# Start of the first FFN: interleaved first weights, PE warm-up, k-outer first four products, and deferred operand splits before the seven-product loop

A Trainium2 kernel in Tile, reviewed for correctness before it was run.

## The reference

~~~python
import math
import jax, jax.numpy as jnp
from jax import lax
import numpy as np
D_MODEL = 1024
BATCH = 1
SEQ = 512
DEPTH = 1
HEAD_DIM = 64
NSA_HEADS = D_MODEL // 2 // HEAD_DIM
NSA_KV_GROUPS = 2
CMP_BLOCK = 32
CMP_STRIDE = 16
CMP_HIDDEN = 256
SEL_BLOCK = 64
SEL_TOPN = 16
NSA_WINDOW = 512
SWA_HEADS = D_MODEL // 2 // HEAD_DIM
SWA_KV_HEADS = 2
SWA_WINDOW = 128
REL_BUCKETS = 32
REL_MAX_DIST = 128
MEM_LEN = 256
XATTN_HEADS = 4
XATTN_HEAD_DIM = D_MODEL // XATTN_HEADS
D_FF = ((8 * D_MODEL // 3 + 127) // 128) * 128
NSA_WIDTH = NSA_HEADS * HEAD_DIM
NSA_KV_WIDTH = NSA_KV_GROUPS * HEAD_DIM
SWA_WIDTH = SWA_HEADS * HEAD_DIM
SWA_KV_WIDTH = SWA_KV_HEADS * HEAD_DIM
IN_WIDTH = NSA_WIDTH + 6 * NSA_KV_WIDTH + 3 * NSA_HEADS + SWA_WIDTH + 2 * SWA_KV_WIDTH + 2 * D_MODEL
Q_BLOCK = 128
EPS = 1e-6
NEG_INF = -1e30
FORCE = 1e4
kernel_name = 'hybrid_nsa_swa_sink_macaron_layer'
def rms_norm(x, g):
    xf = x.astype(jnp.float32)
    y = xf * lax.rsqrt(jnp.mean(xf * xf, axis=-1, keepdims=True) + EPS)
    return (y * g.astype(jnp.float32)).astype(x.dtype)
def swiglu(h, w_gate, w_up, w_down):
    return (jax.nn.silu(h @ w_gate) * (h @ w_up)) @ w_down
def rel_bucket(dist):
    dist = jnp.maximum(dist, 0)
    max_exact = REL_BUCKETS // 2
    d = jnp.maximum(dist, 1).astype(jnp.float32)
    large = max_exact + (jnp.log(d / max_exact) / math.log(REL_MAX_DIST / max_exact)
                         * (REL_BUCKETS - max_exact)).astype(jnp.int32)
    large = jnp.minimum(large, REL_BUCKETS - 1)
    return jnp.where(dist < max_exact, dist, large)
def masked_softmax(logits, mask):
    logits = jnp.where(mask, logits.astype(jnp.float32), NEG_INF)
    p = jax.nn.softmax(logits, axis=-1)
    return jnp.where(mask, p, 0.0)
def sink_softmax(logits, mask, sinks):
    logits = jnp.where(mask, logits.astype(jnp.float32), NEG_INF)
    sink = jnp.broadcast_to(sinks.astype(jnp.float32), logits.shape[:-1] + (1,))
    p = jax.nn.softmax(jnp.concatenate([logits, sink], axis=-1), axis=-1)[..., :-1]
    return jnp.where(mask, p, 0.0)
def token_mixing(h, w_in, cmp_pe_k, cmp_w1_k, cmp_w2_k, cmp_pe_v, cmp_w1_v, cmp_w2_v,
                 attn_sinks, rel_bias, w_up_a, w_up_b, w_out):
    B, S, _ = h.shape
    G, HPG = NSA_KV_GROUPS, NSA_HEADS // NSA_KV_GROUPS
    KB, HPB = SWA_KV_HEADS, SWA_HEADS // SWA_KV_HEADS
    sizes = [NSA_WIDTH] + [NSA_KV_WIDTH] * 6 + [3 * NSA_HEADS, SWA_WIDTH, SWA_KV_WIDTH, SWA_KV_WIDTH,
                                               D_MODEL, D_MODEL]
    splits = [int(s) for s in np.cumsum(sizes)[:-1]]
    proj = h @ w_in
    (q_a, k_c, v_c, k_s, v_s, k_w, v_w, g_nsa, q_b, k_b, v_b, gate_a, gate_b) = jnp.split(proj, splits, axis=-1)
    scale = HEAD_DIM ** -0.5
    q_a = q_a.reshape(B, S, G, HPG, HEAD_DIM) * scale
    k_c, v_c, k_s, v_s, k_w, v_w = [a.reshape(B, S, G, HEAD_DIM) for a in (k_c, v_c, k_s, v_s, k_w, v_w)]
    g_nsa = jax.nn.sigmoid(g_nsa).reshape(B, S, 3, G, HPG)
    q_b = q_b.reshape(B, S, KB, HPB, HEAD_DIM) * scale
    k_b = k_b.reshape(B, S, KB, HEAD_DIM)
    v_b = v_b.reshape(B, S, KB, HEAD_DIM)
    n_cmp = (S - CMP_BLOCK) // CMP_STRIDE + 1
    cmp_start = jnp.arange(n_cmp) * CMP_STRIDE
    cmp_end = cmp_start + CMP_BLOCK - 1
    tok = cmp_start[:, None] + jnp.arange(CMP_BLOCK)[None, :]
    def compress(a, pe, w1, w2):
        blocks = a[:, tok] + pe[None, None, :, None, :]
        flat = blocks.transpose(0, 1, 3, 2, 4).reshape(B, n_cmp, G, CMP_BLOCK * HEAD_DIM)
        return jax.nn.gelu(flat @ w1) @ w2
    kc = compress(k_c, cmp_pe_k, cmp_w1_k, cmp_w2_k)
    vc = compress(v_c, cmp_pe_v, cmp_w1_v, cmp_w2_v)
    n_sel = S // SEL_BLOCK
    top_n = min(SEL_TOPN, n_sel)
    sel_start = jnp.arange(n_sel) * SEL_BLOCK
    ov = (jnp.minimum(cmp_start[:, None] + CMP_BLOCK, sel_start[None, :] + SEL_BLOCK)
          - jnp.maximum(cmp_start[:, None], sel_start[None, :]))
    overlap = (jnp.maximum(ov, 0) / CMP_BLOCK).astype(jnp.float32)
    ks_blk = k_s.reshape(B, n_sel, SEL_BLOCK, G, HEAD_DIM)
    vs_blk = v_s.reshape(B, n_sel, SEL_BLOCK, G, HEAD_DIM)
    k_w_pad = jnp.pad(k_w, ((0, 0), (NSA_WINDOW, 0), (0, 0), (0, 0)))
    v_w_pad = jnp.pad(v_w, ((0, 0), (NSA_WINDOW, 0), (0, 0), (0, 0)))
    k_b_pad = jnp.pad(k_b, ((0, 0), (SWA_WINDOW, 0), (0, 0), (0, 0)))
    v_b_pad = jnp.pad(v_b, ((0, 0), (SWA_WINDOW, 0), (0, 0), (0, 0)))
    bias_a = rel_bias[:, :NSA_HEADS].reshape(REL_BUCKETS, G, HPG)
    bias_b = rel_bias[:, NSA_HEADS:].reshape(REL_BUCKETS, KB, HPB)
    sinks = attn_sinks.reshape(KB, HPB, 1)
    b_ix = jnp.arange(B)[:, None, None, None]
    g_ix = jnp.arange(G)[None, None, :, None]
    blk_j = jnp.arange(n_sel)
    def query_block(c):
        s0 = c * Q_BLOCK
        t = s0 + jnp.arange(Q_BLOCK)
        qa = lax.dynamic_slice_in_dim(q_a, s0, Q_BLOCK, axis=1)
        dist_c = t[:, None] - cmp_end[None, :]
        s_c = jnp.einsum('bqghd,bngd->bqghn', qa, kc) + bias_a[rel_bucket(dist_c)].transpose(0, 2, 3, 1)
        p_c = masked_softmax(s_c, (dist_c >= 0)[:, None, None, :])
        o_c = jnp.einsum('bqghn,bngd->bqghd', p_c.astype(vc.dtype), vc)
        imp = jnp.einsum('bqghn,nj->bqgj', p_c, overlap)
        cur = (t // SEL_BLOCK)[:, None]
        forced = (blk_j[None] == 0) | (blk_j[None] == cur) | (blk_j[None] == cur - 1)
        causal = blk_j[None] * SEL_BLOCK <= t[:, None]
        imp = jnp.where(forced[:, None, :], FORCE, jnp.where(causal[:, None, :], imp, -FORCE))
        _, idx = lax.top_k(imp, top_n)
        ks = ks_blk[b_ix, idx, :, g_ix, :].reshape(B, Q_BLOCK, G, top_n * SEL_BLOCK, HEAD_DIM)
        vs = vs_blk[b_ix, idx, :, g_ix, :].reshape(B, Q_BLOCK, G, top_n * SEL_BLOCK, HEAD_DIM)
        kpos = (idx[..., None] * SEL_BLOCK + jnp.arange(SEL_BLOCK)).reshape(B, Q_BLOCK, G, top_n * SEL_BLOCK)
        dist_s = t[None, :, None, None] - kpos
        s_s = (jnp.einsum('bqghd,bqgkd->bqghk', qa, ks)
               + jnp.moveaxis(bias_a[rel_bucket(dist_s), g_ix], -1, 3))
        p_s = masked_softmax(s_s, (dist_s >= 0)[:, :, :, None, :])
        o_s = jnp.einsum('bqghk,bqgkd->bqghd', p_s.astype(vs.dtype), vs)
        kw = lax.dynamic_slice_in_dim(k_w_pad, s0, NSA_WINDOW + Q_BLOCK, axis=1)
        vw = lax.dynamic_slice_in_dim(v_w_pad, s0, NSA_WINDOW + Q_BLOCK, axis=1)
        kwpos = s0 - NSA_WINDOW + jnp.arange(NSA_WINDOW + Q_BLOCK)
        dist_w = t[:, None] - kwpos[None, :]
        mask_w = (dist_w >= 0) & (dist_w < NSA_WINDOW) & (kwpos[None, :] >= 0)
        s_w = jnp.einsum('bqghd,bkgd->bqghk', qa, kw) + bias_a[rel_bucket(dist_w)].transpose(0, 2, 3, 1)
        p_w = masked_softmax(s_w, mask_w[:, None, None, :])
        o_w = jnp.einsum('bqghk,bkgd->bqghd', p_w.astype(vw.dtype), vw)
        g = lax.dynamic_slice_in_dim(g_nsa, s0, Q_BLOCK, axis=1)
        o_a = g[:, :, 0, :, :, None] * o_c + g[:, :, 1, :, :, None] * o_s + g[:, :, 2, :, :, None] * o_w
        qb = lax.dynamic_slice_in_dim(q_b, s0, Q_BLOCK, axis=1)
        kb = lax.dynamic_slice_in_dim(k_b_pad, s0, SWA_WINDOW + Q_BLOCK, axis=1)
        vb = lax.dynamic_slice_in_dim(v_b_pad, s0, SWA_WINDOW + Q_BLOCK, axis=1)
        kbpos = s0 - SWA_WINDOW + jnp.arange(SWA_WINDOW + Q_BLOCK)
        dist_b = t[:, None] - kbpos[None, :]
        mask_b = (dist_b >= 0) & (dist_b < SWA_WINDOW) & (kbpos[None, :] >= 0)
        s_b = jnp.einsum('bqnhd,bjnd->bqnhj', qb, kb) + bias_b[rel_bucket(dist_b)].transpose(0, 2, 3, 1)
        p_b = sink_softmax(s_b, mask_b[:, None, None, :], sinks)
        o_b = jnp.einsum('bqnhj,bjnd->bqnhd', p_b.astype(vb.dtype), vb)
        return o_a.reshape(B, Q_BLOCK, NSA_WIDTH), o_b.reshape(B, Q_BLOCK, SWA_WIDTH)
    o_a, o_b = lax.map(query_block, jnp.arange(S // Q_BLOCK))
    o_a = o_a.transpose(1, 0, 2, 3).reshape(B, S, NSA_WIDTH)
    o_b = o_b.transpose(1, 0, 2, 3).reshape(B, S, SWA_WIDTH)
    merged = jax.nn.sigmoid(gate_a) * (o_a @ w_up_a) + jax.nn.sigmoid(gate_b) * (o_b @ w_up_b)
    return merged @ w_out
def memory_xattn(h, m, w_xq, w_xkv, w_xo):
    B, S, _ = h.shape
    q = (h @ w_xq).reshape(B, S, XATTN_HEADS, XATTN_HEAD_DIM) * XATTN_HEAD_DIM ** -0.5
    k, v = jnp.split(m @ w_xkv, 2, axis=-1)
    k = k.reshape(B, -1, XATTN_HEADS, XATTN_HEAD_DIM)
    v = v.reshape(B, -1, XATTN_HEADS, XATTN_HEAD_DIM)
    p = jax.nn.softmax(jnp.einsum('bshd,bmhd->bhsm', q, k).astype(jnp.float32), axis=-1)
    o = jnp.einsum('bhsm,bmhd->bshd', p.astype(v.dtype), v)
    return o.reshape(B, S, D_MODEL) @ w_xo
def setup_inputs(seed: int = 0) -> dict:
    key = jax.random.key(seed)
    keys = iter(jax.random.split(key, 40))
    def w(shape, fan_in):
        return jax.random.normal(next(keys), shape, jnp.float32) * fan_in ** -0.5
    def gain(n=D_MODEL):
        return 1.0 + 0.01 * jax.random.normal(next(keys), (DEPTH, n), jnp.float32)
    L = DEPTH
    return {
        'x': jax.random.normal(next(keys), (BATCH, SEQ, D_MODEL), jnp.float32),
        'mem': jax.random.normal(next(keys), (BATCH, MEM_LEN, D_MODEL), jnp.float32),
        'norm_ffn1': gain(),
        'w1_gate': w((L, D_MODEL, D_FF), D_MODEL),
        'w1_up': w((L, D_MODEL, D_FF), D_MODEL),
        'w1_down': w((L, D_FF, D_MODEL), D_FF),
        'norm_mix': gain(),
        'w_in': w((L, D_MODEL, IN_WIDTH), D_MODEL),
        'cmp_pe_k': 0.1 * jax.random.normal(next(keys), (L, CMP_BLOCK, HEAD_DIM), jnp.float32),
        'cmp_w1_k': w((L, CMP_BLOCK * HEAD_DIM, CMP_HIDDEN), CMP_BLOCK * HEAD_DIM),
        'cmp_w2_k': w((L, CMP_HIDDEN, HEAD_DIM), CMP_HIDDEN),
        'cmp_pe_v': 0.1 * jax.random.normal(next(keys), (L, CMP_BLOCK, HEAD_DIM), jnp.float32),
        'cmp_w1_v': w((L, CMP_BLOCK * HEAD_DIM, CMP_HIDDEN), CMP_BLOCK * HEAD_DIM),
        'cmp_w2_v': w((L, CMP_HIDDEN, HEAD_DIM), CMP_HIDDEN),
        'attn_sinks': jax.random.normal(next(keys), (L, SWA_HEADS), jnp.float32),
        'rel_bias': 0.5 * jax.random.normal(next(keys), (REL_BUCKETS, NSA_HEADS + SWA_HEADS), jnp.float32),
        'w_up_a': w((L, NSA_WIDTH, D_MODEL), NSA_WIDTH),
        'w_up_b': w((L, SWA_WIDTH, D_MODEL), SWA_WIDTH),
        'w_out': w((L, D_MODEL, D_MODEL), D_MODEL),
        'norm_xattn': gain(),
        'norm_mem': gain(),
        'w_xq': w((L, D_MODEL, D_MODEL), D_MODEL),
        'w_xkv': w((L, D_MODEL, 2 * D_MODEL), D_MODEL),
        'w_xo': w((L, D_MODEL, D_MODEL), D_MODEL),
        'norm_ffn2': gain(),
        'w2_gate': w((L, D_MODEL, D_FF), D_MODEL),
        'w2_up': w((L, D_MODEL, D_FF), D_MODEL),
        'w2_down': w((L, D_FF, D_MODEL), D_FF),
        'norm_final': 1.0 + 0.01 * jax.random.normal(next(keys), (D_MODEL,), jnp.float32),
    }
def reference(x, mem, norm_ffn1, w1_gate, w1_up, w1_down, norm_mix, w_in,
              cmp_pe_k, cmp_w1_k, cmp_w2_k, cmp_pe_v, cmp_w1_v, cmp_w2_v,
              attn_sinks, rel_bias, w_up_a, w_up_b, w_out,
              norm_xattn, norm_mem, w_xq, w_xkv, w_xo,
              norm_ffn2, w2_gate, w2_up, w2_down, norm_final):
    for l in range(DEPTH):
        x = x + 0.5 * swiglu(rms_norm(x, norm_ffn1[l]), w1_gate[l], w1_up[l], w1_down[l])
        x = x + token_mixing(rms_norm(x, norm_mix[l]), w_in[l],
                             cmp_pe_k[l], cmp_w1_k[l], cmp_w2_k[l], cmp_pe_v[l], cmp_w1_v[l], cmp_w2_v[l],
                             attn_sinks[l], rel_bias, w_up_a[l], w_up_b[l], w_out[l])
        x = x + memory_xattn(rms_norm(x, norm_xattn[l]), rms_norm(mem, norm_mem[l]), w_xq[l], w_xkv[l], w_xo[l])
        x = x + 0.5 * swiglu(rms_norm(x, norm_ffn2[l]), w2_gate[l], w2_up[l], w2_down[l])
    return rms_norm(x, norm_final)
_drawn_inputs = setup_inputs
def setup_inputs(seed=0):
    import zlib
    import numpy as np
    out = dict(_drawn_inputs(seed))
    spreads = {}
    factors = {'norm_ffn1': 8.0,
     'norm_mix': 8.0,
     'cmp_pe_k': 8.0,
     'cmp_pe_v': 14.906,
     'attn_sinks': 43.416,
     'norm_xattn': 8.0,
     'norm_mem': 8.0,
     'norm_ffn2': 47.871,
     'norm_final': 29.997}
    for name, (base, spread) in spreads.items():
        noise = np.random.default_rng([zlib.crc32(name.encode()), seed]).standard_normal(out[name].shape)
        drawn = base * np.exp(spread * noise) if base else spread * noise
        out[name] = __import__('jax').numpy.asarray(drawn.astype(out[name].dtype))
    for name, factor in factors.items():
        out[name] = (out[name] * factor).astype(out[name].dtype)
    return out
~~~

## The kernel before

This version passed the check below.

Parts that the change does not touch are left out, as marked.

~~~python
import math
from contextlib import ExitStack, contextmanager
import numpy as np
import concourse.bass as bass
import concourse.tile as tile
from concourse import mybir
from concourse._compat import with_exitstack
F32 = mybir.dt.float32
F32R = mybir.dt.float32r
AF = mybir.ActivationFunctionType
ALU = mybir.AluOpType
AX = mybir.AxisListType
PSUM = bass.MemoryType.PSUM
P = 128
D = 1024
S = 512
KT = D // P
NT = S // P
FF = 2816
FT = FF // P
MEM = 256
MT = MEM // P
NCMP = 31
EPS = 1e-6
NEG = -1e30
BIG = 3.0e38
SA = 912
FA = 1040
FB = 384
VC = 408
DOWN = (8, 8, 6)
OFF = (0, 128, 384, 768)
NB = 46
NE = 23
NSTD = {"1": 6, "2": 4}
PREP = {"1": (1, 3), "2": (0, 1)}
NEARLY = 4
AHEAD = 40
LB = 3
PB = 3
STEP = 512
SCALE_V = (128, 512)
QA = 4
QB0 = 14
QB = 2
UP0 = 2
UPD = 2
WA = 27
SLOT_A = "STSffTSfPSTSfPTffPfP"
SLOT_B = "fSSfTTSfffPP"
GRP = ((0,), (1,), (2, 3))
@with_exitstack
def hybrid_layer(ctx: ExitStack, tc: tile.TileContext, a: dict):
    nc = tc.nc
    class Engine:
# ... lines 56 to 58 left out
        def __getattr__(self, name):
            call = getattr(self.engine, name)
            if not Engine.pinned:
                return call
            return lambda *args, **kw: tc.keep_in_program_order(call(*args, **kw))
    @contextmanager
    def ordered():
        Engine.pinned = True
        yield
        Engine.pinned = False
    V, A, T, SY, G = (Engine(e) for e in (nc.vector, nc.scalar, nc.tensor, nc.sync, nc.gpsimd))
    g = ctx.enter_context(tc.tile_pool(name="g", bufs=1))
    ps = ctx.enter_context(tc.tile_pool(name="ps", bufs=1, space=PSUM))
    def bank(tag):
        n = {"d": 3, "s": 2, "t": 2, "o": 1}[tag]
        return ps.tile([P, 512], F32, tag=tag, name=f"ps_{tag}", bufs=n)
    def f32(ap):
        return ap.bitcast(F32)
    def big(dt, name):
        return g.tile([P, S], dt, tag="B", name=name, bufs=NB)
    def raw_tile():
        return g.tile([P, 1024], F32, tag="wr", name="wr", bufs=3)
    def split(h, l, src):
        A.activation(h, src, AF.Copy)
        V.tensor_sub(l, src, f32(h))
    def wpair():
        return (g.tile([P, 1024], F32R, tag="wh", name="wh", bufs=2),
                g.tile([P, 1024], F32R, tag="wl", name="wl", bufs=2))
    def wload(src, cols=1024, step=STEP):
        raw = raw_tile()
        nc.sync.dma_start(raw[:, :cols], src)
        h, l = wpair()
        with tc.high_priority(offset=AHEAD):
            for c in range(0, cols, step):
                e = min(cols, c + step)
                split(h[:, c:e], l[:, c:e], raw[:, c:e])
        return h, l
    def dense_steps(out, chunks, mh, ml, first=None, step=STEP):
        total = 3 * sum(n for _, n in chunks)
        i = k = 0
        for src, n in chunks:
            h, l = first or wload(src, n * P, step)
            for kk in range(n):
                c = slice(kk * P, (kk + 1) * P)
                for w, m in ((h, mh[k]), (h, ml[k]), (l, mh[k])):
                    yield T.matmul(out, w[:, c], m, start=i == 0, stop=i == total - 1)
                    i += 1
                k += 1
    def dense(*args, **kw):
        for _ in dense_steps(*args, **kw):
            pass
    x = [big(F32, f"x{k}") for k in range(KT)]
    def load_x(k):
        nc.sync.dma_start(x[k], a["x"][k * P:(k + 1) * P, :])
    raw0 = [raw_tile(), raw_tile()]
    src0 = [a["w1_gate"][0], a["w1_up"][0]]
    gains = g.tile([P, 6 * KT], F32, name="gains")
    nc.scalar.dma_start(gains, a["gains"])
    def load_w(i, c0, c1):
        nc.sync.dma_start(raw0[i][:, c0:c1], src0[i][:, c0:c1])
    load_w(0, 0, 256)
    load_x(0)
    load_w(1, 0, 256)
    load_x(1)
    load_w(0, 256, 1024)
    load_x(2)
    load_w(1, 256, 1024)
    for k in range(3, KT):
        load_x(k)
    ident = g.tile([P, P], F32, name="ident")
    nc.gpsimd.dma_start(ident, a["ident"])
    pe = g.tile([P, 64], F32, name="pe")
    sinks = g.tile([P, 8], F32, name="sinks")
    rowm = g.tile([P, 1], F32, name="rowm")
    ones = g.tile([P, 1], F32, name="ones")
    V.memset(ones, 1.0)
    xh = [big(F32R, f"xh{k}") for k in range(KT)]
    xl = [big(F32R, f"xl{k}") for k in range(KT)]
    class Norm:
        def __init__(self, width, tag, nsq=1, tsq=None, tacc=None):
            self.tsq = tsq or ("sq" + tag, nsq)
            self.tacc = tacc or ("acc" + tag, 1)
            self.w = width
            self.n = width // P
            self.tag = tag
            self.acc = None
        def feed(self, pool, src):
            sq = pool.tile([P, self.w], F32, tag=self.tsq[0], name="sq", bufs=self.tsq[1])
            A.activation(sq[:, :self.w], src, AF.Square)
            if self.acc is None:
                self.acc = pool.tile([P, self.w], F32, tag=self.tacc[0], name="acc", bufs=self.tacc[1])
                V.tensor_copy(self.acc[:, :self.w], sq[:, :self.w])
            else:
                V.tensor_add(self.acc[:, :self.w], self.acc[:, :self.w], sq[:, :self.w])
        def sums(self):
            st = bank("t")
            for j in range(self.n):
                T.matmul(st[:, j:j + 1], self.acc[:, j * P:(j + 1) * P], ones, start=True, stop=True)
            return st
        def sums2(self, more, c0):
            st = bank("t")
            n = more.shape[1] // P
            for i, (src, o) in enumerate(((self.acc, c0), (more, 0))):
                for j in range(n):
                    T.matmul(st[:, j:j + 1], src[:, o + j * P:o + (j + 1) * P], ones,
                             start=i + j == 0, stop=i == 1, skip_group_check=True)
            return st
        def rstd(self, st, n):
            v = g.tile([P, NT], F32, tag="nv", name="nv", bufs=2)[:, :n]
            r = g.tile([P, NT], F32, tag="nr" + self.tag, name="nr", bufs=2)[:, :n]
            e = g.tile([P, NT], F32, tag="ne", name="ne", bufs=2)[:, :n]
            V.tensor_scalar(v, st[:, :n], 1.0 / D, EPS, op0=ALU.mult, op1=ALU.add)
            A.activation(e, v, AF.Sqrt)
            V.reciprocal(r, e)
            V.tensor_mul(e, r, v)
            V.scalar_tensor_tensor(e, e, -0.5, r, op0=ALU.mult, op1=ALU.mult)
            V.scalar_tensor_tensor(r, e, 1.5, r, op0=ALU.add, op1=ALU.mult)
            return r
        def finish(self):
            n = self.n
            r = self.rstd(self.sums(), n)
            bc = bank("t")
            for j in range(n):
                T.matmul(bc[:, j * P:(j + 1) * P], r[:, j:j + 1].to_broadcast([P, P]), ident,
                         start=True, stop=True)
            rb = g.tile([P, S], F32, tag="rb" + self.tag, name="rb", bufs=1)[:, :self.w]
            A.activation(rb, bc[:, :self.w], AF.Copy)
            self.r, self.rb = r, rb
            return self
    def gain(i, k):
        return gains[:, i * KT + k:i * KT + k + 1]
    def scale_split(h, l, src, gcol):
        A.activation(h, src, AF.Copy, scale=gcol)
        V.scalar_tensor_tensor(l, src, gcol, f32(h), op0=ALU.mult, op1=ALU.subtract)
    def ffn(pool, tag, nrm_in, gin, nrm, gi, first=None, hook=None, done=None):
        def ext(name, dt=F32):
            return pool.tile([P, S], dt, tag="E", name=name, bufs=NE)
        wsrc = {"g": a[f"w{tag}_gate"], "u": a[f"w{tag}_up"]}
        act, ah, al = [None] * FT, [None] * FT, [None] * FT
        def act_split(f):
            ah[f], al[f] = (big(F32R, n) if f < 15 else ext(n, F32R) for n in ("ah", "al"))
            split(ah[f], al[f], act[f])
        blk = {n: [None, None] for n in ("b11", "b21", "b22", "n1", "t3", "n2", "t4")}
        nstd = NSTD[tag]
        def halves(t):
            return t.rearrange("p (j c) -> p j c", j=2)
        def prepare(i):
            ys = []
            for z, k0 in (("h", 2 * i), ("l", 2 * i + 4)):
                y = pool.tile([P, 1024], F32, tag=("h2", "h4")[i] + z, name="y", bufs=1)
                for j in range(2):
                    V.scalar_tensor_tensor(y[:, j * S:(j + 1) * S], x[k0 + j], gain(gin, k0 + j), nrm_in.rb,
                                           op0=ALU.mult, op1=ALU.mult)
                ys.append(halves(y))
            yt, yb = ys
            ta, tb_, ba, bb = yt[:, :, :256], yt[:, :, 256:], yb[:, :, :256], yb[:, :, 256:]
            sums = {n: big(F32, n + "s") for n in ("n1", "t3", "n2", "t4")}
            v = {n: halves(t) for n, t in sums.items()}
            V.tensor_sub(v["n1"], ta, tb_)
            V.tensor_sub(v["t3"], bb, tb_)
            V.scalar_tensor_tensor(v["n2"], v["n1"], -1.0, bb, op0=ALU.mult, op1=ALU.subtract)
            V.scalar_tensor_tensor(v["t4"], v["n2"], -1.0, ba, op0=ALU.mult, op1=ALU.subtract)
            for n, src in (("b11", ta), ("b21", ba), ("b22", bb)):
                h, l = big(F32R, n), big(F32R, n)
                A.activation(halves(h), src, AF.Copy)
                V.tensor_sub(halves(l), src, halves(f32(h)))
                blk[n][i] = h, l
            for n in ("t3", "t4", "n2", "n1"):
                h, l = ext(n, F32R), ext(n, F32R)
                split(h, l, sums[n])
                blk[n][i] = h, l
        pairs = [(w, f) for f in range(nstd, FT, 2) for w in "gu"]
        NQ = len(pairs)
        q_ = [dict() for _ in range(NQ)]
        def load(q):
            w, f = pairs[q]
            q_[q]["r1"] = raw_tile()
            SY.dma_start(q_[q]["r1"], wsrc[w][f])
        def load1(q):
            w, f = pairs[q]
            d = q_[q]
            w = wsrc[w]
            d["s"] = pool.tile([P, 1024], F32, tag="S", name="s31", bufs=3)
            s31 = halves(d["s"])
            o = w[f + 1]
            SY.dma_start(s31, bass.AP(o.tensor, o.offset, [[1024, P], [0, 2], [1, 512]]))
            o = w[f]
            G.dma_start(s31, bass.AP(o.tensor, o.offset, [[1024, P], [P * 1024 + 512, 2], [1, 512]]),
                        accum_op=ALU.add)
        def load2(q):
            w, f = pairs[q]
            q_[q]["r2"] = pool.tile([P, 1024], F32, tag="R2", name="r2", bufs=1)
            SY.dma_start(q_[q]["r2"][:, 512:], wsrc[w][f + 1][:, 512:])
        for f in range(nstd):
            pg, pu = bank("d"), bank("d")
            fg, fu = first if first and f == 0 else (None, None)
            dense(pg, [(wsrc["g"][f], KT)], xh, xl, fg, step=1024)
            t1 = ext("t1")
            V.tensor_mul(t1, pg, nrm_in.rb)
            s1 = ext("s1")
            A.activation(s1, t1, AF.Silu)
            V.tensor_mul(s1, s1, nrm_in.rb)
            dense(pu, [(wsrc["u"][f], KT)], xh, xl, fu, step=1024)
            act[f] = big(F32, "act")
            V.tensor_mul(act[f], pu, s1)
            if f == nstd - 3:
                with ordered():
                    load1(0)
            if f in PREP[tag]:
                prepare(PREP[tag].index(f))
            if f == nstd - 2:
                with ordered():
                    load1(1)
                    load1(2)
                    load2(0)
        def hl(tag_, n):
            return tuple(pool.tile([P, n], F32R, tag=tag_ + z, name=tag_ + z, bufs=1) for z in "hl")
        def s2(q):
            d = q_[q]
            d["s2"] = ext("s2")
            V.tensor_add(d["s2"], d["s"][:, 512:], d["r1"][:, :512])
        def s4(q):
            d = q_[q]
            V.tensor_add(d["r2"][:, :512], d["s2"], d["r1"][:, 512:])
        def h1(q):
            d = q_[q]
            d["h1"] = wpair()
            split(*d["h1"], d["r1"])
        def h2(q):
            d = q_[q]
            h, l = d["h2"] = hl("h2", 1024)
            split(h[:, :512], l[:, :512], d["s"][:, :512])
            split(h[:, 512:], l[:, 512:], d["s2"])
        def h3(q):
            d = q_[q]
            d["h3"] = hl("h3", 512)
            split(*d["h3"], d["s"][:, 512:])
        def h4(q):
            d = q_[q]
            d["h4"] = hl("h4", 1024)
            split(*d["h4"], d["r2"])
        def product(out, w, c0, n, start=False):
            i = 0
            for k in range(4):
                c = slice(c0 + k * P, c0 + (k + 1) * P)
                bh, bl = (t[:, k % 2 * 256:k % 2 * 256 + 256] for t in blk[n][k // 2])
                for ww, m in ((w[0], bh), (w[0], bl), (w[1], bh)):
                    T.matmul(out, ww[:, c], m, start=start and i == 0, stop=i == 11, skip_group_check=True)
                    i += 1
        def join_b(q):
            d = q_[q]
            d["c2"] = ext("c2")
            V.tensor_add(d["c2"][:, 256:], d["gb"], d["p7"])
        def join_a(q):
            d = q_[q]
            V.tensor_add(d["c2"][:, :256], d["x"], d["p7"])
            w, f = pairs[q]
            if w == "g":
                d["sg1"] = ext("sg")
                A.activation(d["sg1"], d["c2"], AF.Silu, scale=-1.0)
            else:
                act[f + 1] = big(F32, "act")
                V.scalar_tensor_tensor(act[f + 1], d["c2"], -1.0, q_[q - 1]["sg1"],
                                       op0=ALU.mult, op1=ALU.mult)
        def out_g(q, half):
            d = q_[q]
            w, f = pairs[q]
            c = slice(half * 256, half * 256 + 256)
            g = d["gb" if half else "ga"]
            if w == "g":
                if not half:
                    d["sg0"] = ext("sg")
                A.activation(d["sg0"][:, c], g, AF.Silu)
            else:
                if not half:
                    act[f] = big(F32, "act")
                V.tensor_mul(act[f][:, c], g, q_[q - 1]["sg0"][:, c])
        with ordered():
            load(0)
            load(1)
        for n in "sstt":
            t = bank(n)
            T.matmul(t, xh[0][:, :P], xl[0], start=True, stop=True, skip_group_check=True)
        def chunks(m):
            ch, o = [], 0
            for n in DOWN:
                ch.append((a[f"w{tag}_down"][m][:, o * P:(o + n) * P], n))
                o += n
            return ch
        def down_weights(m, c):
            src, n = chunks(m)[c]
            return wload(src, n * P)
        ahead = []
        def seven():
            h1(0)
            s2(0)
            h2(0)
            early = list(range(NEARLY))
            for q in range(NQ + 1):
                d = q_[q] if q < NQ else None
                e = q_[q - 1] if q else None
                if d:
                    x_, ga, gb = (bank(n)[:, :256] for n in "dst")
                    d["x"], d["ga"], d["gb"] = x_, ga, gb
                    product(x_, d["h1"], 0, "b11", True)
                    A.activation(ga, x_, AF.Copy)
                    h3(q)
                    if q + 3 < NQ:
# ... lines 367 to 371 left out
                    p7 = bank("o")[:, :256]
                    product(p7, d["h2"], 0, "t3", True)
                    t = ext("p7")[:, :256]
                    A.activation(t, p7, AF.Copy)
                    d["p7"] = t
                    if q + 1 < NQ:
                        h1(q + 1)
                if e:
                    join_b(q - 1)
                    product(e["x"], e["h4"], 512, "t4")
                    join_a(q - 1)
                if d:
                    s4(q)
                    product(x_, d["h2"], 512, "n2")
                    A.activation(gb, x_, AF.Copy)
                    if q + 1 < NQ:
                        h2(q + 1)
                    product(ga, d["h1"], 512, "b21")
                    out_g(q, 0)
                if e:
                    product(e["gb"], e["h4"], 0, "b22")
                    out_g(q - 1, 1)
                if q + 1 >= NQ:
                    ahead.append(down_weights(q + 1 - NQ, 0))
                if d:
                    h4(q)
                    if q + 1 < NQ:
                        load2(q + 1)
                    if early:
                        act_split(early.pop(0))
                    product(gb, d["h3"], 0, "n1")
        with ordered():
            seven()
        def finish_m(m, pd):
            V.scalar_tensor_tensor(x[m], pd, 0.5, x[m], op0=ALU.mult, op1=ALU.add)
            if done:
                done(m)
            else:
                nrm.feed(pool, x[m])
        if hook:
            hook(0)
        two = [bank("d"), bank("d")]
        o = 0
        for c, n in enumerate(DOWN):
            ws = [ahead[m] if c == 0 else down_weights(m, c) for m in range(2)]
            for f in range(o, o + n):
                if ah[f] is None:
                    act_split(f)
            for m in range(2):
                h, l = ws[m]
                for kk in range(n):
                    cc = slice(kk * P, (kk + 1) * P)
                    f = o + kk
                    for z, (w, v) in enumerate(((h, ah[f]), (h, al[f]), (l, ah[f]))):
                        T.matmul(two[m], w[:, cc], v, start=f == 0 and z == 0, stop=f == FT - 1 and z == 2)
            o += n
        for m in range(2):
            finish_m(m, two[m])
        for m in range(2, KT):
            if hook:
                hook(m)
            pd = bank("d")
            if done and m == KT - 1:
                for c0 in (0, S // 2):
                    c = slice(c0, c0 + S // 2)
                    dense(pd[:, :S // 2], chunks(m), [t[:, c] for t in ah], [t[:, c] for t in al])
                    V.scalar_tensor_tensor(x[m][:, c], pd[:, :S // 2], 0.5, x[m][:, c], op0=ALU.mult, op1=ALU.add)
                    done(m, c0)
                    pd = bank("d") if c0 == 0 else None
                continue
            dense(pd, chunks(m), ah, al, step=1024)
            finish_m(m, pd)
        if not done:
            for m in range(KT):
                xh[m], xl[m] = big(F32R, f"xh{m}"), big(F32R, f"xl{m}")
                scale_split(xh[m], xl[m], x[m], gain(gi, m))
    fa_d = tc.dram_tile([8, FA], F32, name="fa_d")
    fb_d = tc.dram_tile([8, FB], F32, name="fb_d")
    fa_r = [tc.dram_tile([P, FA], F32, name=f"fa_r{h}") for h in range(8)]
    fb_r = [tc.dram_tile([P, FB], F32, name=f"fb_r{h}") for h in range(8)]
    x_d = tc.dram_tile([KT, P, S], F32, name="x_d")
    with tc.tile_pool(name="f1", bufs=1, reuse_waits="tile") as pool:
        first = [wpair(), wpair()]
        def part(i, c0, c1):
            h, l = first[i]
            split(h[:, c0:c1], l[:, c0:c1], raw0[i][:, c0:c1])
        n1 = Norm(S, "x", tsq=("E", NE), tacc=("E", NE))
        with ordered():
            part(0, 0, 256)
            for k in range(KT + 4):
                if k < KT:
                    scale_split(xh[k], xl[k], x[k], gain(0, k))
                    if k < 3:
                        part(*((1, 0, 256), (0, 256, 1024), (1, 256, 1024))[k])
                if k >= 4:
                    n1.feed(pool, x[k - 4])
        n1.finish()
        tb = {}
        TB = ((0, 1024, "h2h", "h4h"), (1024, FA + FB - 1024, "h2l", "h4l"))
        def tables(m):
            if m == 0:
                tb["rel"] = pool.tile([33, 16], F32, name="rel")
                G.dma_start(tb["rel"], a["rel"])
                G.dma_start(pe, a["pe"])
                G.dma_start(rowm, a["rowm"])
                G.dma_start(sinks, a["sinks"].to_broadcast([P, 8]))
                for c0, n, _, _ in TB:
                    tb[c0] = pool.tile([P, 1024], F32, tag="S", name="oh32", bufs=3)
# ... lines 480 to 483 left out
            rr = pool.tile([P, 16], F32R, name="rr")
            with ordered():
                V.memset(rr.bitcast(F32), 0.0)
                split(rr[:33], rr[64:97], rel)
            for c0, n, t_oh, t_f in TB:
                oh32 = tb[c0]
                oh = pool.tile([P, 1024], F32R, tag=t_oh, name="oh", bufs=1)
                A.activation(oh[:, :n], oh32[:, :n], AF.Copy)
                fab = pool.tile([P, 1024], F32, tag=t_f, name="fab", bufs=1)
                for lo, hi, hs, dst in ((0, FA, slice(0, 8), fa_d), (FA, FA + FB, slice(8, 16), fb_d)):
                    for e0 in range(max(c0, lo), min(c0 + n, hi), 512):
                        e1 = min(e0 + 512, c0 + n, hi)
                        c = slice(e0 - c0, e1 - c0)
                        b = bank("t")
                        T.matmul(b[:8, :e1 - e0], rr[:, hs], oh[:, c], start=True, stop=True)
                        V.tensor_copy(fab[:8, c], b[:8, :e1 - e0])
                        nc.gpsimd.dma_start(dst[:, e0 - lo:e1 - lo], fab[:8, c])
            for r, d, n in ((fa_r, fa_d, FA), (fb_r, fb_d, FB)):
                for j in range(4):
                    for h in (j, 4 + j):
                        nc.gpsimd.dma_start(r[h], d[h:h + 1].to_broadcast([P, n]))
        n2 = Norm(S, "x", tsq=("E", NE), tacc=("E", NE))
        ffn(pool, "1", n1, 0, n2, 1, first, tables)
        for k in range(KT):
            nc.gpsimd.dma_start(x_d[k], x[k])
        n2.finish()
    rb, rs = n2.rb, n2.r
    n3 = Norm(S, "x", tsq=("q32", 1), tacc=("osw", 1))
    with tc.tile_pool(name="mix", bufs=1, reuse_waits="tile") as mp:
        def tmp(tag, n=1, dt=F32):
            return mp.tile([P, S], dt, tag=tag, name=tag, bufs=n)
        def small(name, w=4, n=3):
            return mp.tile([P, w], F32, tag="sm" + name, name=name, bufs=n)
        def ltile():
            return mp.tile([P, 1280], F32, tag="L", name="L", bufs=LB)
        def win(i):
            return [(a["w_in"][i], KT)]
        nsink = mp.tile([P, 8], F32, name="nsink")
        V.tensor_scalar(nsink, sinks, -1.0, None, op0=ALU.mult)
        hr = mp.tile([P, NT], F32, name="hr")
        V.tensor_scalar(hr, rs, 0.5, None, op0=ALU.mult)
        cst = ltile()
        w2k, w2v, zero = cst[:, 64:320], cst[:, 320:448], cst[:, 448:576]
        nc.sync.dma_start(w2k, a["w2k"])
        nc.sync.dma_start(w2v, a["w2v"])
        V.memset(zero, 0.0)
        vcs = [[mp.tile([P, P], F32R, name=f"vcs{gg}{i}") for i in range(2)] for gg in range(2)]
        fh = [big(F32R, "fh").rearrange("p (j c) -> p j c", c=P) for _ in range(4)]
        fl = [big(F32R, "fl").rearrange("p (j c) -> p j c", c=P) for _ in range(4)]
        def compress_in(kind):
            pj = bank("d")
            dense(pj, win(kind), xh, xl)
            c32 = tmp("q32")
            V.tensor_mul(c32, pj, rb)
            cv = c32.rearrange("p (n s) -> p n s", s=16)
            for b in range(2):
                f = big(F32, "F").rearrange("p (j g n) -> p j g n", g=2, n=32)
                V.memset(f[:, :, :, NCMP:], 0.0)
                for par in range(2):
                    for gg in range(2):
                        src = cv[gg * 64:(gg + 1) * 64, b:b + NCMP, par::2].rearrange("p n j -> p j n")
                        pv = pe[gg * 64:(gg + 1) * 64, kind * 32 + (par != gg) * 16 + b * 8:][:, :8]
                        V.tensor_add(f[par * 64:(par + 1) * 64, :, gg, :NCMP], src,
# ... lines 547 to 596 left out
        def wide(n):
            return mp.tile([P, 544], F32R, tag="kks", name=n, bufs=4)
# ... lines 599 to 632 left out
        gsig = mp.tile([P, 24, NT], F32, name="gsig")
        vst = [mp.tile([P, 6, 2, 64], F32R, name=f"vst{i}") for i in range(NT)]
# ... lines 635 to 662 left out
        def gather(po, o32, gg):
# ... lines 664 to 667 left out
            V.tensor_add(o32[own], po[own], t[own])
        def pvmm(po, cols, w, h, l, src, start=False):
            T.matmul(po[:, cols], w, h[:, src], start=start, stop=False, skip_group_check=True)
            T.matmul(po[:, cols], w, l[:, src], start=False, stop=False, skip_group_check=True)
# ... lines 672 to 681 left out
        def head_a(h, q):
            gg = h // 4
            hd = {}
            def start(br):
                if br:
                    hd["strip"] = mp.tile([P, SA], F32, tag="strA", name="strA", bufs=2)
                    fap = fa_r[h][0, 127:127 + SA]
                    nc.gpsimd.dma_start(hd["strip"], bass.AP(fap.tensor, fap.offset, [[FA - 1, P], [1, SA]]))
                else:
                    hd["lc"] = mp.tile([P, NT, 32], F32, tag="lc", name="lc", bufs=2)
                hd[br] = ltile(), small("ms"), small("ss")
            def cadd(i, src):
                c = 31 + (3 - i) * P
                V.tensor_add(hd["lc"][:, i, :], src, hd["strip"][:, c:c + 497:16])
# ... lines 696 to 722 left out
            def cmp_norm():
# ... lines 724 to 735 left out
                c2 = hd["c2"] = mp.tile([P, 256], F32R, tag="c2", name="c2", bufs=1)
                cz = c2.rearrange("p (a z i) -> p a z i", a=2, z=2)
                split(cz[:, :, 0, :], cz[:, :, 1, :], lc.rearrange("p (a i) n -> p a (i n)", a=2))
            def turn(br, g):
# ... lines 740 to 749 left out
                L = hd[br][0]
# ... lines 751 to 779 left out
        def head_b(h, q):
            gg = h // 4
            hd = {}
            def part(i):
                return hd["L"][:, i * 256 + (P if i == 0 else 0):(i + 1) * 256]
            def start():
                hd["strip"] = mp.tile([P, 256], F32, tag="strB", name="strB", bufs=2)
# ... lines 787 to 837 left out
        gt = {}
        def gate(ab, m):
            pj = bank("d")
            yield from dense_steps(pj, win((13, 21)[ab] + m), xh, xl)
# ... lines 842 to 844 left out
            gt[ab, m] = t
        def up(which, m0, oh, ol, then):
            h, l = wload(a[which][m0 // 2])
            for mm in range(2):
# ... lines 849 to 963 left out
    with tc.tile_pool(name="xa", bufs=1, reuse_waits="tile") as xp:
        def halves(n):
            out = []
            for k in range(0, KT, 2):
# ... lines 968 to 970 left out
        def tmp(tag, n=1, dt=F32):
            return xp.tile([P, S], dt, tag=tag, name=tag, bufs=n)
# ... lines 973 to 1011 left out
        def xscores(hd, q):
            L = xp.tile([P, NT, MEM], F32, tag="xL", name="xL", bufs=2)
            ss = xp.tile([P, NT], F32, tag="xs", name="xs", bufs=2)
            mx = xp.tile([P, NT], F32, tag="xm", name="xm", bufs=2)
# ... lines 1016 to 1026 left out
            r = xp.tile([P, NT], F32, tag="xr", name="xr", bufs=2)
# ... lines 1028 to 1057 left out
        for m in range(KT):
            pj = bank("d")
            dense(pj, [(a["w_xo"][m], KT)], oh, ol)
            V.tensor_add(x[m], pj, x[m])
            scale_split(xh[m], xl[m], x[m], gain(3, m))
            n4.feed(xp, x[m])
        n4.finish()
    n5 = Norm(S, "x", tsq=("E", NE), tacc=("E", NE))
    with tc.tile_pool(name="f2", bufs=1, reuse_waits="tile") as pool:
        gx = []
        halves = [[], []]
        def turn(half, i, ks):
            if len(halves[half]) <= i:
                halves[half].append(bank(("ssot", "ddds")[half][i]))
            for k in ks:
                c = (k - 4 * half) * P
                T.transpose(halves[half][i][:, c:c + P], gx[k][:, i * P:(i + 1) * P], ident)
        def finish(c0):
            c = slice(c0, c0 + S // 2)
            tiles = range(c0 // P, c0 // P + 2)
            m = KT - 1
            sq = pool.tile([P, S], F32, tag="E", name="sq", bufs=NE)[:, :S // 2]
            A.activation(sq, x[m][:, c], AF.Square)
            V.tensor_scalar(gx[m][:, c], x[m][:, c], gain(4, m), None, op0=ALU.mult)
            for i in tiles:
                turn(1, i, range(4, m))
# ... lines 1084 to 1087 left out
            for i in tiles:
                o = pool.tile([P, D], F32, tag="S", name="out", bufs=3)
                rr = r[:, i % 2:i % 2 + 1]
                A.activation(o[:, :512], halves[0][i], AF.Copy, scale=rr)
                V.tensor_scalar(o[:, 512:], halves[1][i], rr, None, op0=ALU.mult)
                if c0:
                    nc.scalar.dma_start(a["out"][i * P:(i + 1) * P, :512], o[:, :512])
                    nc.sync.dma_start(a["out"][i * P:(i + 1) * P, 512:], o[:, 512:])
                else:
                    (nc.sync if i % 2 else nc.scalar).dma_start(a["out"][i * P:(i + 1) * P, :], o)
        def done(m, c0=0):
            if c0 == 0:
                gx.append(big(F32, "gx"))
            if m == KT - 1:
                finish(c0)
                return
            A.activation(gx[m], x[m], AF.Copy, scale=gain(4, m))
            n5.feed(pool, x[m])
            if m == 3:
                for i in range(NT):
                    turn(0, i, range(4))
        ffn(pool, "2", n4, 3, n5, None, done=done)
OUT = (S, D)
def _tiles(w):
    kk, n = w.shape
    return np.ascontiguousarray(
        w.reshape(kk // P, P, n // P, P).transpose(2, 1, 0, 3).reshape(n // P, P, kk))
def _buckets():
    d = np.arange(S)
    dm = np.maximum(d, 1).astype(np.float32)
    large = 16 + (np.log(dm / np.float32(16)) / np.float32(math.log(128 / 16)) * np.float32(16)).astype(np.int32)
    large = np.minimum(large, 31)
    return np.where(d < 16, d, large)
def _onehot(width, top, limit):
    bk = _buckets()
    oh = np.zeros((33, width), np.float32)
    for c in range(width):
        d = top - c
        oh[bk[d] if 0 <= d < limit else 32, c] = 1.0
    return oh
def _layout(inp):
    f = {k: np.asarray(v) for k, v in inp.items()}
    out = {}
    out["x"] = f["x"][0].T
    out["mem"] = f["mem"][0].T
    gl = [f["norm_ffn1"][0], f["norm_mix"][0], f["norm_xattn"][0], f["norm_ffn2"][0], f["norm_final"], f["norm_mem"][0]]
    out["gains"] = np.concatenate([v.reshape(KT, P).T for v in gl], axis=1)
    for t in "12":
        out[f"w{t}_gate"] = _tiles(f[f"w{t}_gate"][0])
        out[f"w{t}_up"] = _tiles(f[f"w{t}_up"][0])
        out[f"w{t}_down"] = _tiles(f[f"w{t}_down"][0])
    w = f["w_in"][0]
    def pair(c0):
        return np.concatenate(
            [w[:, c0 + hd * 64:c0 + hd * 64 + 64] for j in range(4) for hd in (j, 4 + j)], axis=1)
    cols = [w[:, 512:640], w[:, 640:768], w[:, 768:896], w[:, 1024:1152], w[:, 1816:1944],
            pair(0), pair(1304), w[:, 2072:3096], w[:, 3096:4120]]
    out["w_in"] = _tiles(np.concatenate(cols, axis=1))
    vc = np.concatenate([w[:, 896:1024], w[:, 1152:1280], w[:, 1944:2072], w[:, 1280:1304]], axis=1)
    out["vcat"] = vc.reshape(KT, P, VC).transpose(1, 0, 2).reshape(P, KT * VC)
    pes = []
    for n in "kv":
        p = f[f"cmp_pe_{n}"][0].reshape(16, 2, 64)
        pes.append(p.transpose(1, 2, 0).reshape(P, 16))
        pes.append(p[:, ::-1].transpose(1, 2, 0).reshape(P, 16))
    out["pe"] = np.concatenate(pes, axis=1)
    w1 = np.concatenate([f[f"cmp_w1_{n}"][0].reshape(8, 2, P, 256) for n in "kv"], axis=3)
    out["cw1"] = w1.transpose(0, 2, 1, 3).reshape(8, P, 1024)
    k2 = f["cmp_w2_k"][0].reshape(2, P, 64)
    out["w2k"] = np.concatenate([k2, k2], axis=2).transpose(1, 0, 2).reshape(P, 256)
    out["w2v"] = f["cmp_w2_v"][0].reshape(2, P, 64).transpose(1, 0, 2).reshape(P, 128)
    out["sinks"] = f["attn_sinks"].reshape(1, 8)
    out["rel"] = np.concatenate([f["rel_bias"], np.full((1, 16), NEG, np.float32)], axis=0)
    for n, s in (("wua", "w_up_a"), ("wub", "w_up_b")):
        r = f[s][0].reshape(2, 4, 64, D).transpose(1, 0, 2, 3).reshape(S, D)
        t = _tiles(r)
        out[n] = t.reshape(4, 2, P, S).transpose(0, 2, 1, 3).reshape(4, P, 2 * S)
    out["w_out"] = _tiles(f["w_out"][0])
    out["w_xq"] = _tiles(f["w_xq"][0])
    out["w_xo"] = _tiles(f["w_xo"][0])
    kv = f["w_xkv"][0]
    out["w_xk"] = _tiles(kv[:, :D])
    out["w_xv"] = kv[:, D:].reshape(4, 2, P, 2, 512).transpose(3, 0, 2, 1, 4).reshape(2, 4, P, 1024)
    out["ident"] = np.eye(P, dtype=np.float32)
    oh = np.concatenate([_onehot(FA, 511, S), _onehot(FB, 255, 128)], axis=1)
    gap = np.zeros((31, FA + FB), np.float32)
    out["oh"] = np.concatenate([oh, gap, oh, gap], axis=0)
    out["rowm"] = (np.arange(P) >= 31).astype(np.float32).reshape(P, 1)
    return {k: np.ascontiguousarray(v) for k, v in out.items()}
def kernel(**inputs):
    import concourse.bacc as _bacc
# ... lines 1179 to 1182 left out
    for name, v in _layout(inputs).items():
        arrays[f"in_{name}_dram"] = v
        aps[name] = nc.dram_tensor(f"in_{name}_dram", v.shape, F32, kind="ExternalInput").ap()
    aps["out"] = nc.dram_tensor("out_0_dram", OUT, F32, kind="ExternalOutput").ap()
    with _tile.TileContext(nc) as tc:
        hybrid_layer(tc, aps)
    r = _run(nc, [arrays], core_ids=[0])
    return r.results[0]["out_0_dram"].reshape(1, S, D)
~~~

## The change

The change shortens the time before the tensor engine does dense work. The first two gate and two up tiles of FFN 1 come from a new host array, `w1_first`. They are multiplied k by k into four PSUM banks as each slice of `x` arrives, after nine matmuls on zeros that wake the PE clock. In both FFNs, most operand splits of the second `prepare` call are put off until the first product that needs them, and the first `h1` split is cut in two so that the loop starts sooner.

~~~diff
--- before.py
+++ after.py
@@ -32,10 +32,11 @@
 OFF = (0, 128, 384, 768)
 NB = 46
 NE = 23
 NSTD = {"1": 6, "2": 4}
-PREP = {"1": (1, 3), "2": (0, 1)}
+PREP = {"1": (2, 4), "2": (0, 1)}
 NEARLY = 4
+WARM = 9
 AHEAD = 40
 LB = 3
 PB = 3
 STEP = 512
@@ -92,13 +93,13 @@
             for c in range(0, cols, step):
                 e = min(cols, c + step)
                 split(h[:, c:e], l[:, c:e], raw[:, c:e])
         return h, l
-    def dense_steps(out, chunks, mh, ml, first=None, step=STEP):
+    def dense_steps(out, chunks, mh, ml, step=STEP):
         total = 3 * sum(n for _, n in chunks)
         i = k = 0
         for src, n in chunks:
-            h, l = first or wload(src, n * P, step)
+            h, l = wload(src, n * P, step)
             for kk in range(n):
                 c = slice(kk * P, (kk + 1) * P)
                 for w, m in ((h, mh[k]), (h, ml[k]), (l, mh[k])):
                     yield T.matmul(out, w[:, c], m, start=i == 0, stop=i == total - 1)
@@ -109,23 +110,23 @@
             pass
     x = [big(F32, f"x{k}") for k in range(KT)]
     def load_x(k):
         nc.sync.dma_start(x[k], a["x"][k * P:(k + 1) * P, :])
-    raw0 = [raw_tile(), raw_tile()]
-    src0 = [a["w1_gate"][0], a["w1_up"][0]]
+    raw0 = []
     gains = g.tile([P, 6 * KT], F32, name="gains")
     nc.scalar.dma_start(gains, a["gains"])
-    def load_w(i, c0, c1):
-        nc.sync.dma_start(raw0[i][:, c0:c1], src0[i][:, c0:c1])
-    load_w(0, 0, 256)
+    def load_w(i, c0=0, c1=1024):
+        if c0 == 0:
+            raw0.append(raw_tile())
+        nc.sync.dma_start(raw0[i][:, c0:c1], a["w1_first"][i][:, c0:c1])
+    load_w(0, 0, 512)
     load_x(0)
-    load_w(1, 0, 256)
+    load_w(0, 512, 1024)
     load_x(1)
-    load_w(0, 256, 1024)
-    load_x(2)
-    load_w(1, 256, 1024)
-    for k in range(3, KT):
-        load_x(k)
+    for i in range(1, 4):
+        load_w(i)
+        load_x(2 * i)
+        load_x(2 * i + 1)
     ident = g.tile([P, P], F32, name="ident")
     nc.gpsimd.dma_start(ident, a["ident"])
     pe = g.tile([P, 64], F32, name="pe")
     sinks = g.tile([P, 8], F32, name="sinks")
@@ -198,8 +199,9 @@
         def act_split(f):
             ah[f], al[f] = (big(F32R, n) if f < 15 else ext(n, F32R) for n in ("ah", "al"))
             split(ah[f], al[f], act[f])
         blk = {n: [None, None] for n in ("b11", "b21", "b22", "n1", "t3", "n2", "t4")}
+        late = {}
         nstd = NSTD[tag]
         def halves(t):
             return t.rearrange("p (j c) -> p j c", j=2)
         def prepare(i):
@@ -217,17 +219,22 @@
             V.tensor_sub(v["n1"], ta, tb_)
             V.tensor_sub(v["t3"], bb, tb_)
             V.scalar_tensor_tensor(v["n2"], v["n1"], -1.0, bb, op0=ALU.mult, op1=ALU.subtract)
             V.scalar_tensor_tensor(v["t4"], v["n2"], -1.0, ba, op0=ALU.mult, op1=ALU.subtract)
-            for n, src in (("b11", ta), ("b21", ba), ("b22", bb)):
-                h, l = big(F32R, n), big(F32R, n)
-                A.activation(halves(h), src, AF.Copy)
-                V.tensor_sub(halves(l), src, halves(f32(h)))
+            raw = {"b11": ta, "b21": ba, "b22": bb}
+            def block(n):
+                if n in raw:
+                    h, l = big(F32R, n), big(F32R, n)
+                    split(halves(h), halves(l), raw[n])
+                else:
+                    h, l = ext(n, F32R), ext(n, F32R)
+                    split(h, l, sums[n])
                 blk[n][i] = h, l
-            for n in ("t3", "t4", "n2", "n1"):
-                h, l = ext(n, F32R), ext(n, F32R)
-                split(h, l, sums[n])
-                blk[n][i] = h, l
+            for n in blk:
+                if i == 0 or n in ("b11", "t3"):
+                    block(n)
+                else:
+                    late[n] = block
         pairs = [(w, f) for f in range(nstd, FT, 2) for w in "gu"]
         NQ = len(pairs)
         q_ = [dict() for _ in range(NQ)]
         def load(q):
@@ -249,17 +256,20 @@
             w, f = pairs[q]
             q_[q]["r2"] = pool.tile([P, 1024], F32, tag="R2", name="r2", bufs=1)
             SY.dma_start(q_[q]["r2"][:, 512:], wsrc[w][f + 1][:, 512:])
         for f in range(nstd):
-            pg, pu = bank("d"), bank("d")
-            fg, fu = first if first and f == 0 else (None, None)
-            dense(pg, [(wsrc["g"][f], KT)], xh, xl, fg, step=1024)
+            if first and f < 2:
+                pg, pu = first[2 * f:2 * f + 2]
+            else:
+                pg, pu = bank("d"), bank("d")
+                dense(pg, [(wsrc["g"][f], KT)], xh, xl, step=1024)
             t1 = ext("t1")
             V.tensor_mul(t1, pg, nrm_in.rb)
             s1 = ext("s1")
             A.activation(s1, t1, AF.Silu)
             V.tensor_mul(s1, s1, nrm_in.rb)
-            dense(pu, [(wsrc["u"][f], KT)], xh, xl, fu, step=1024)
+            if not (first and f < 2):
+                dense(pu, [(wsrc["u"][f], KT)], xh, xl, step=1024)
             act[f] = big(F32, "act")
             V.tensor_mul(act[f], pu, s1)
             if f == nstd - 3:
                 with ordered():
@@ -297,8 +307,11 @@
             d = q_[q]
             d["h4"] = hl("h4", 1024)
             split(*d["h4"], d["r2"])
         def product(out, w, c0, n, start=False):
+            for e in (n, "b22" if n == "b21" else n):
+                if e in late:
+                    late.pop(e)(e)
             i = 0
             for k in range(4):
                 c = slice(c0 + k * P, c0 + (k + 1) * P)
                 bh, bl = (t[:, k % 2 * 256:k % 2 * 256 + 256] for t in blk[n][k // 2])
@@ -349,9 +362,12 @@
             src, n = chunks(m)[c]
             return wload(src, n * P)
         ahead = []
         def seven():
-            h1(0)
+            d = q_[0]
+            h, l = d["h1"] = wpair()
+            for c in (slice(0, 512), slice(512, 1024)):
+                split(h[:, c], l[:, c], d["r1"][:, c])
             s2(0)
             h2(0)
             early = list(range(NEARLY))
             for q in range(NQ + 1):
@@ -450,20 +466,32 @@
     fa_r = [tc.dram_tile([P, FA], F32, name=f"fa_r{h}") for h in range(8)]
     fb_r = [tc.dram_tile([P, FB], F32, name=f"fb_r{h}") for h in range(8)]
     x_d = tc.dram_tile([KT, P, S], F32, name="x_d")
     with tc.tile_pool(name="f1", bufs=1, reuse_waits="tile") as pool:
-        first = [wpair(), wpair()]
-        def part(i, c0, c1):
-            h, l = first[i]
-            split(h[:, c0:c1], l[:, c0:c1], raw0[i][:, c0:c1])
         n1 = Norm(S, "x", tsq=("E", NE), tacc=("E", NE))
+        warm = pool.tile([P, 1], F32R, name="warm")
         with ordered():
-            part(0, 0, 256)
+            V.memset(f32(warm), 0.0)
+            for _ in range(WARM):
+                T.matmul(bank("t"), warm.to_broadcast([P, P]), warm.to_broadcast([P, S]), start=True, stop=True)
+            first = [bank(n) for n in "ddss"]
             for k in range(KT + 4):
                 if k < KT:
-                    scale_split(xh[k], xl[k], x[k], gain(0, k))
-                    if k < 3:
-                        part(*((1, 0, 256), (0, 256, 1024), (1, 256, 1024))[k])
+                    if k % 2 == 0:
+                        h, l = wpair()
+                    cols = ((0, 512), (512, 1024))[k % 2] if k < 2 else (0, 1024)
+                    if k < 2 or k % 2 == 0:
+                        c = slice(*cols)
+                        A.activation(h[:, c], raw0[k // 2][:, c], AF.Copy)
+                    A.activation(xh[k], x[k], AF.Copy, scale=gain(0, k))
+                    if k < 2 or k % 2 == 0:
+                        V.tensor_sub(l[:, c], raw0[k // 2][:, c], f32(h[:, c]))
+                    V.scalar_tensor_tensor(xl[k], x[k], gain(0, k), f32(xh[k]), op0=ALU.mult, op1=ALU.subtract)
+                    for z, (w, m) in enumerate(((h, xh), (l, xh), (h, xl))):
+                        for t in range(4):
+                            o = k % 2 * 512 + t * P
+                            T.matmul(first[t], w[:, o:o + P], m[k], start=k == 0 and z == 0,
+                                     stop=k == KT - 1 and z == 2)
                 if k >= 4:
                     n1.feed(pool, x[k - 4])
         n1.finish()
         tb = {}
@@ -1135,8 +1163,10 @@
     for t in "12":
         out[f"w{t}_gate"] = _tiles(f[f"w{t}_gate"][0])
         out[f"w{t}_up"] = _tiles(f[f"w{t}_up"][0])
         out[f"w{t}_down"] = _tiles(f[f"w{t}_down"][0])
+    w1 = np.stack([out[f"w1_{n}"][t].reshape(P, KT, P) for t in range(2) for n in ("gate", "up")], axis=2)
+    out["w1_first"] = w1.reshape(P, 4, 1024).transpose(1, 0, 2)
     w = f["w_in"][0]
     def pair(c0):
         return np.concatenate(
             [w[:, c0 + hd * 64:c0 + hd * 64 + 64] for j in range(4) for hd in (j, 4 + j)], axis=1)
~~~

## The check

The check is the build for the chip, then a run in the instruction-level simulator with its race detector on. The run must end, and the outputs must be finite and agree with the reference within bounds. The ways it can end:

A. it passes
B. a data race: two accesses to the same memory (SBUF, PSUM or DRAM) that nothing orders, a PSUM bank conflict among them
C. a semaphore race: a wait that different increments can meet, or an increment or clear that is not ordered with a wait and can change what the wait sees
D. deadlock or hang: instructions wait on each other for ever, whether the build finds the cycle, the simulator stops, or the run times out
E. NaN or inf turns up in an output or on the way
F. wrong values: finite, but they differ from the reference by more than the check allows
G. a read of memory that was never written or still holds another tile's data, or an access out of bounds
H. the build refuses the kernel: no space, an operand or instruction that the hardware rules do not allow, or a check of the builder such as low-precision accumulation
I. the chip stops the program with an error

## The review, before the run

**New weight layout.** `_tiles` gives `[tile, p, k*128+c]`. The stack makes `[P, KT, 4, P]`, and `reshape(P, 4, 1024)` puts slice k, tile t at row `k//2`, column `k%2*512 + t*128`. The matmul uses exactly that, `o = k % 2 * 512 + t * P`. The order is gate0, up0, gate1, up1, and `first[2 * f:2 * f + 2]` reads it as pg, pu. Safe.

**Splits in the k loop.** At k=0 and k=1 the halves 0:512 and 512:1024 of one pair are filled. From k=2 each even k fills a whole pair, and odd k reuses `h, l`. No unwritten column is read. Four pairs share two `wh`/`wl` slots. Pair k=4 waits for the matmuls of k=0 and 1, which come earlier in the pinned order.

**PSUM.** `first` takes two `d` and two `s` banks, one group per bank. Start is set only at k=0, z=0, and stop only at k=7, z=2, so no start clears another group's bits (the Trainium skill's page "PSUM — Partial Sum Buffer"). At f=2, pg takes the third `d` bank, and pu waits for the read of `first[0]`. The warm-up cycles the two `t` banks with one engine writing and nobody reading. The older `"sstt"` warm-up also left its banks unread.

**Fourth raw tile (least trusted).** Tag `wr` has three slots and `raw0` now has four tiles. The write of `raw0[3]` stands before the reads of `raw0[0]`, so it must wait for them. Those reads are pinned with `A.activation(xh[k], ...)`, and `xh[0]` shares tag `B` with x6 and x7, whose loads stand after `load_w(3)`. If x6 and x7 had to follow `load_w(3)`, there would be a cycle: `load_w(3)` waits for the k=1 split, the split waits for `xh[0]`, and `xh[0]` waits for x6 and x7. But `load_x` uses `nc.sync`, not the pinned `SY`, and both loads are ready with `B` slots free. They can pass the blocked load, which leaves no cycle.

**Deferred blocks.** The y tiles of `prepare(1)` hold tags `h4h` and `h4l`, one slot each, and `h4(0)` writes the same tags. Only b21 and b22 still read y then. `product(ga, d["h1"], 512, "b21")` pops both, and it runs before `h4(q)`. n2 is popped earlier in trip 0, n1 at the end of trip 0, and t4 in trip 1. The last two read `sums`, not y. b11 and t3 are made at once. Every `blk[n][1]` is therefore set before use.

**Slots of `B` (46).** Before the loop of FFN 1: x 8, xh/xl 16, acts 6, first blocks 6, sums of the second call 4, b11 2. That is 42, or 46 if the first call's sums linger. Inside the loop xh/xl are free. The old peak stays, and the kept sums are gone by trip 1. FFN 2 has fewer acts at this stage.

**Slots of `E` (23).** The sixteen block halves are the same and arrive later, so the peak does not grow.

**Other checks.** `warm` adds one small tile to a nearly full SBUF. By the visible tiles, about 206 KiB of large buffers plus about 1.4 KiB of small ones stay under the usable space of about 208 KiB.

`V.memset(f32(warm), 0.0)` before an F32R matmul follows `rr`, which was accepted. The zero-step F32R operands are new; only the F32 form stood before, in `Norm.finish`. That is a small build risk.

`f32(halves(h))` matches the existing `cz` use of `split`. `dense_steps` loses `first`, and the visible callers pass `step` by keyword. `ffn` "2" gets `first=None` and takes the old path.

**Numerics.** The same three partial products are summed in another order. Gain and `rb` are applied as before.

Chances: A 0.76, B 0.02, C 0.01, D 0.09, E 0.01, F 0.02, G 0.02, H 0.06, I 0.01.

Forecast: A

## The result

The version passed the check.

## An earlier try

An earlier version of this change deadlocked:

~~~text
DeadlockException: Deadlock detected!
Tile r2_818 (needed by I-819, InstDMACopy from kernel.py::64) is waiting for a slot of tag 'R2' of pool 'f1' (bufs=1); all of that tag's slots are held by r2_629.
Tile h4l_815 (needed by I-817, InstTensorTensor from kernel.py::64) is waiting for a slot of tag 'h4l' (without tag= or offset=, a tile's tag is its name) of pool 'f1' (bufs=1); all of that tag's slots are held by y_604.
If the tiles on a line above must be live at the same time, raise bufs= for their tag or give some of them another tag.
  line 1216, in kernel: with _tile.TileContext(nc) as tc:
~~~

From that version to this one:

~~~diff
--- before.py
+++ after.py
@@ -302,20 +302,21 @@
         def h3(q):
             d = q_[q]
             d["h3"] = hl("h3", 512)
             split(*d["h3"], d["s"][:, 512:])
         def h4(q):
             d = q_[q]
             d["h4"] = hl("h4", 1024)
             split(*d["h4"], d["r2"])
         def product(out, w, c0, n, start=False):
-            if n in late:
-                late.pop(n)(n)
+            for e in (n, "b22" if n == "b21" else n):
+                if e in late:
+                    late.pop(e)(e)
             i = 0
             for k in range(4):
                 c = slice(c0 + k * P, c0 + (k + 1) * P)
                 bh, bl = (t[:, k % 2 * 256:k % 2 * 256 + 256] for t in blk[n][k // 2])
                 for ww, m in ((w[0], bh), (w[0], bl), (w[1], bh)):
                     T.matmul(out, ww[:, c], m, start=start and i == 0, stop=i == 11, skip_group_check=True)
                     i += 1
         def join_b(q):
             d = q_[q]
~~~

## Which parts matter

Each of these was run through the same check:

- the change without its part at lines 100 to 127 (from `h, l = first or wload(src, n * P, step)`) of the kernel before: was refused by the build ("IndexError: list index out of range /   line 1218, in kernel: hybrid_layer(tc, aps) /   line 484, in hybrid_layer: A.activation(h[:, c], raw0[k // 2][:, c], AF.Copy)")

## Why

**Deferred blocks against `h4`.** This place is decided by a run. `prepare(1)` puts its two y tiles in tags `h4h` (yt) and `h4l` (yb), each with `bufs=1`. `ba` and `bb`, which feed b21 and b22, are views of yb, so yb keeps the `h4l` slot until both splits have read it. `h4(q)` writes new tiles of the same tags, and `seven()` runs under `with ordered()`, which pins its calls through `V`, `A`, `T`, `SY` and `G`.

The earlier try popped only the block named by the running product. In code order the trip q=0 has `product(ga, d["h1"], 512, "b21")`, then `h4(0)`, then `load2(1)`. The b22 product stands under `if e:`, which is first true at q=1. So the `tensor_sub` in `h4(0)`, the first writer of `h4l` after y, stood before the b22 split, the last reader of y. The waiter held VectorE's pinned order, and the b22 split's `tensor_sub` stood behind it.

The tool names this pair: `h4l_815`, needed by an `InstTensorTensor`, against `y_604`. The `R2` line follows from it: `load2(1)` waits for the tile of `load2(0)`, which `h4(0)` has yet to finish reading. `h4h` is not listed, which fits: after b11 and the sums nothing reads yt.

The passing version has `for e in (n, "b22" if n == "b21" else n):`. Both blocks are split at the b21 product, ahead of `h4(0)`, so y is free in time. n1 and t4 may stay late because they read `sums`, which are `B` tiles.

**Fourth raw tile.** `wr` has three slots, so the load of `raw0[3]` waits for the readers of `raw0[0]` at k=0 and k=1. Between those readers stands the write of `xh[0]`, whose tag `B` must first serve x6 and x7. Their loads are written after `load_w(3)`, outside any `ordered()` block, so nothing shown ties them to the blocked load. The pass shows that an order exists. A version with these loads pinned would, by this reading, close a cycle; not run.

**Layout and the run with a part left out.** `w1_first` row k//2, column `k%2*512 + t*128` is what `o = k % 2 * 512 + t * P` reads. With lines 100 to 127 of the old kernel kept, `raw0` has two tiles and `raw0[k // 2]` runs off the list at k=4, so the build stops. That shows the k loop and the four loads belong together. It says nothing about slot order. A wrong axis in the `np.stack` would mix gate and up columns and give wrong values; not run.

**PSUM.** Each of the four banks in `first` carries one group, with start only at `k == 0 and z == 0` and stop only at the last k. On a chip, setting start at z=0 of every k would drop the earlier slices; not run.

**What is not settled.** The slot counts for `B` and `E` and the SBUF total are reckoned from the lines shown; the pass confirms only that they fit. No run isolates the `WARM` matmuls, the new `PREP` values, or the two-part first `h1` split.

## On a chip

The pass leaves open whether nine matmuls on zeros wake the PE clock in time and whether the start is faster at all. The Trainium skill's page "TensorE: Matmul & The Clock Gate" says the clock follows a free-running activity window, so the effect depends on its phase at kernel start; no chip run is shown.

## The review in hindsight

The forecast was right. The deciding step was in the deferred blocks: `product(ga, d["h1"], 512, "b21")` pops both b21 and b22 "and it runs before `h4(q)`". The earlier try deadlocked for want of exactly that.

Three remarks remain; none changes a conclusion of the review.

- The review gave the least trust to the fourth raw tile, while the one deadlock shown came from the deferred blocks.
- Its reason there, "`load_x` uses `nc.sync`, not the pinned `SY`", holds, since `nc.sync` bypasses `Engine`, but it is narrower than it need be. `Engine` pins only while `Engine.pinned` is set, and the loads stand outside any `ordered()` block, so `SY` would have left them unpinned too if `Engine.pinned` starts false (its first value is not in the lines shown).
- It spoke of y in both `h4h` and `h4l`. Both `ba` and `bb` come from `yb`, so only `h4l` is at stake, as the tool line shows.

## What to carry to other kernels

When work that reads a tile is put off until first use, find the tile of the same tag that will reuse its slot (with `bufs=1`, the next one) and check that its first write stands after the last deferred reader, above all where engines are pinned to program order. Do this for every consumer that shares the source tile: here b21 was early enough and b22, one trip later, was not. In a deadlock report with several lines, look for the wait that explains the others; here the `R2` line only followed from the `h4l` line.
